# A change to a kernel

A Trainium2 kernel in Tile. Each change is traced through the code before it is run; then its result is given, and at the end why.

## The inputs

From the reference program:

~~~python
D_MODEL = 1024
BATCH = 1
SEQ = 1024
DEPTH = 1
GRID_W = 64
N_ATT_HEADS = 8
ATT_HEAD_DIM = 64
D_ATT = N_ATT_HEADS * ATT_HEAD_DIM
WIN_H_MAX = 8
WIN_W = 16
Q_BLOCK_W = 16
KV_BLOCK_W = Q_BLOCK_W + WIN_W
N_COL_BLOCKS = GRID_W // Q_BLOCK_W
D_REC = D_MODEL
N_REC_BLOCKS = 16
REC_BLOCK = D_REC // N_REC_BLOCKS
CONV_W = 4
LRU_C = 8.0
N_DIR = 2
D_FF = 4 * D_MODEL
EPS = 1e-6
D_IN = 3 * D_ATT + 2 * D_REC + 2 * D_MODEL
SPLITS = [int(v) for v in np.cumsum([D_ATT, D_ATT, D_ATT, D_REC, D_REC, D_MODEL])]
kernel_name = "hybrid_natten_rglru_gated_encoder"
_drawn_inputs = setup_inputs
def setup_inputs(seed: int = 0) -> dict:
    key = jax.random.key(seed)
    ks = jax.random.split(key, 20)
    f32 = jnp.float32
    nrm = lambda k, shape, fan_in: jax.random.normal(k, shape, f32) * (fan_in ** -0.5)
    x = jax.random.normal(ks[0], (BATCH, SEQ, D_MODEL), f32)
    ln1_g = 1.0 + 0.05 * jax.random.normal(ks[1], (DEPTH, D_MODEL), f32)
    w_in = nrm(ks[2], (DEPTH, D_MODEL, D_IN), D_MODEL)
    b_in = 0.02 * jax.random.normal(ks[3], (DEPTH, D_IN), f32)
    rpb = 0.02 * jax.random.normal(ks[4], (DEPTH, N_ATT_HEADS, 2 * WIN_H_MAX - 1, 2 * WIN_W - 1), f32)
    w_att_o = nrm(ks[5], (DEPTH, D_ATT, D_MODEL), D_ATT)
    conv_w = nrm(ks[6], (DEPTH, CONV_W, D_REC), CONV_W)
    conv_b = 0.02 * jax.random.normal(ks[7], (DEPTH, D_REC), f32)
    w_rg_a = nrm(ks[8], (DEPTH, N_DIR, N_REC_BLOCKS, REC_BLOCK, REC_BLOCK), REC_BLOCK)
    b_rg_a = 0.02 * jax.random.normal(ks[9], (DEPTH, N_DIR, D_REC), f32)
    w_rg_i = nrm(ks[10], (DEPTH, N_DIR, N_REC_BLOCKS, REC_BLOCK, REC_BLOCK), REC_BLOCK)
    b_rg_i = 0.02 * jax.random.normal(ks[11], (DEPTH, N_DIR, D_REC), f32)
    a_c = jax.random.uniform(ks[12], (DEPTH, N_DIR, D_REC), f32, 0.9, 0.999)
    a0 = a_c ** (1.0 / LRU_C)
    lru_lambda = jnp.log(a0) - jnp.log1p(-a0)
    w_rec_o = nrm(ks[13], (DEPTH, D_REC, D_MODEL), D_REC)
    w_out = nrm(ks[14], (DEPTH, D_MODEL, D_MODEL), D_MODEL)
    ln2_g = 1.0 + 0.05 * jax.random.normal(ks[15], (DEPTH, D_MODEL), f32)
    w_ff1 = nrm(ks[16], (DEPTH, D_MODEL, D_FF), D_MODEL)
    w_ff2 = nrm(ks[17], (DEPTH, D_FF, D_MODEL), D_FF)
    lnf_g = 1.0 + 0.05 * jax.random.normal(ks[18], (D_MODEL,), f32)
    return {"x": x, "ln1_g": ln1_g, "w_in": w_in, "b_in": b_in, "rpb": rpb,
            "w_att_o": w_att_o, "conv_w": conv_w, "conv_b": conv_b,
            "w_rg_a": w_rg_a, "b_rg_a": b_rg_a, "w_rg_i": w_rg_i, "b_rg_i": b_rg_i,
            "lru_lambda": lru_lambda, "w_rec_o": w_rec_o, "w_out": w_out,
            "ln2_g": ln2_g, "w_ff1": w_ff1, "w_ff2": w_ff2, "lnf_g": lnf_g}
def setup_inputs(seed=0):
    import zlib
    import numpy as np
    out = dict(_drawn_inputs(seed))
    spreads = {}
    factors = {'rpb': 37.053, 'b_rg_a': 34.065, 'b_rg_i': 25.203}
    for name, (base, spread) in spreads.items():
        noise = np.random.default_rng([zlib.crc32(name.encode()), seed]).standard_normal(out[name].shape)
        drawn = base * np.exp(spread * noise) if base else spread * noise
        out[name] = __import__('jax').numpy.asarray(drawn.astype(out[name].dtype))
    for name, factor in factors.items():
        out[name] = (out[name] * factor).astype(out[name].dtype)
    return out
~~~

## The kernel

This version passes the check below. Parts that the changes do not touch are left out, as marked.

~~~python
import numpy as np
import concourse.bass as bass
from concourse import mybir
from concourse.masks import make_identity
F32 = mybir.dt.float32
F32R = mybir.dt.float32r
AF = mybir.ActivationFunctionType
ALU = mybir.AluOpType
AX = mybir.AxisListType
P = 128
S = 1024
D = 1024
KD = 8
# ... lines 14 to 21 left out
for _name, _w in (("g1", 8), ("g2", 8), ("bq", 4), ("bk", 4), ("bu", 8), ("by", 8),
                  ("bga", 8), ("bgr", 8), ("cw", 32), ("cb", 8), ("ba", 16), ("bi", 16), ("lam", 16)):
    PC[_name] = _n
    _n += _w
NPRM = _n
ROW_START = [min(max(r - 4, 0), 8) for r in range(16)]
COL_START = [0, 8, 24, 32]
BASE = [0, 4]
def emit(tc, x, prm, wst, wv, wg, watt, wrec, wout, wff1, wff2, tb, bv, lnf, out):
    nc = tc.nc
    pe, act, dve, pool, sp = nc.tensor, nc.scalar, nc.vector, nc.gpsimd, nc.sync
    from contextlib import ExitStack
# ... lines 34 to 45 stand in the diff
            return f"{s}_{uid[0]}"
        def T(name, dt=F32, shape=(P, 1024)):
# ... lines 48 to 53 stand in the diff
            return sm.tile([P, 1], F32, tag="s", name=nm(name))
        def PM():
            return pm.tile([P, 1024], F32, tag="m", name=nm("pm"))
        def PA():
            return pa.tile([P, 512], F32, tag="p", name=nm("pa"))
        main = []
        side = []
        def M(fn):
            main.append(fn)
            return len(main) - 1
        def SD(pos, fn):
            side.append((pos, len(side), fn))
        class Obj:
            pass
# ... lines 68 to 81 stand in the diff
            SD(use - lead[0], dma)
            SD(use - lead[1], hi)
            SD(use - lead[2], lo)
            return o
        ident = cp.tile([P, P], F32, name="ident")
        pr = cp.tile([P, NPRM], F32, name="pr")
        bvb = cp.tile([P, 512], F32, name="bvb")
        epst = cp.tile([P, 1], F32, name="epst")
        bq8 = cp.tile([P, 4], F32, name="bq8")
        spp = cp.tile([P, 16], F32, name="spp")
        spn = cp.tile([P, 16], F32, name="spn")
        def col(name, j):
            c = PC[name] + j
# ... lines 95 to 101 stand in the diff
            t1 = cp.tile([P, 16], F32, name="sp1")
            t2 = cp.tile([P, 16], F32, name="sp2")
            t3 = cp.tile([P, 16], F32, name="sp3")
            dve.tensor_scalar(t0, lam, -1.0, None, ALU.mult)
            dve.tensor_tensor(t1, t0, lam, ALU.max)
            act.activation(t2, t1, AF.Exp, scale=-1.0)
            dve.tensor_scalar(t1, t2, 2.0, None, ALU.add)
# ... lines 109 to 112 left out
            for kk in range(8, -1, -1):
                dve.tensor_mul(t3, t3, t2)
                dve.tensor_scalar(t3, t3, 1.0 / (2 * kk + 1), None, ALU.add)
            dve.tensor_mul(t3, t3, t1)
            dve.tensor_scalar(t0, t0, 0.0, None, ALU.max)
            dve.scalar_tensor_tensor(t0, t3, 2.0, t0, ALU.mult, ALU.add)
# ... lines 119 to 130 stand in the diff
            dve.tensor_scalar(u, u, -0.5, 1.5, ALU.mult, ALU.add)
            dve.tensor_mul(r, r, u)
            return r
        class Half:
            def __init__(self, name):
                self.name = name
                self.t = {}
            def alloc(self, b):
                for part in ("h", "l"):
                    for kk in range(4):
                        self.t[part, b, kk] = T(self.name + part, F32R, (P, 2, 512))
            def at(self, part, k, a, n):
                return self.t[part, a // 512, k // 2][:, k % 2, a % 512:a % 512 + n]
        class Full:
            def __init__(self, objs):
                self.objs = objs
            def at(self, part, k, a, n):
                o = self.objs[k]
                return (o.hi if part == "h" else o.lo)[:, a:a + n]
        def put_T(objs, src, t, gname):
            for b in range(2):
                pt = PA()
                for c in range(4):
                    k = b * 4 + c
                    pe.transpose(pt[:, c * P:(c + 1) * P], src[:, k * P:(k + 1) * P], ident)
                for c in range(4):
                    k = b * 4 + c
                    g = col(gname, k)
                    pp = pt[:, c * P:(c + 1) * P]
                    hi = objs.at("h", k, t * P, P)
                    lo = objs.at("l", k, t * P, P)
                    act.activation(hi, pp, AF.Copy, scale=g)
# ... lines 163 to 178 stand in the diff
            wvj.append(o)
            def dma(i=i, o=o):
                o.st = T("ws", F32, (P, 2, 512))
                sp.dma_start(o.st, wv[i])
            def sp_(o=o):
                o.hi = T("wh", F32R, (P, 2, 512))
# ... lines 185 to 201 stand in the diff
                        o.ps = PM()
                    ps = o.ps[:, :512]
                    for k in (2 * q, 2 * q + 1):
                        w = wvj[q]
                        lh = hT.at("h", k, t * P, P)
                        ll = hT.at("l", k, t * P, P)
                        pe.matmul(ps, lh, w.hi[:, k % 2, :], start=(k == 0), stop=False)
                        pe.matmul(ps, lh, w.lo[:, k % 2, :], start=False, stop=False)
                        pe.matmul(ps, ll, w.hi[:, k % 2, :], start=False, stop=(k == 7))
                    if q == 3:
                        if t % 2 == 0:
                            vsb[t // 2] = T("v", F32, (P, 2, 512))
                        dve.tensor_add(vsb[t // 2][:, t % 2, :], ps, bvb)
                return run
# ... lines 216 to 218 left out
        V = [[None, None] for _ in range(4)]
        def gather_v(g):
            for b in range(2):
                V[g][b] = T("V", F32, (P, 2, 512))
            for n in range(4):
                for rr in range(4):
                    t = rr // 2
                    p0 = (rr % 2) * 64 + COL_START[n]
                    sp.dma_start(V[g][n // 2][rr * 32:(rr + 1) * 32, n % 2, :], vsb[g][p0:p0 + 32, t, :])
        for g in range(4):
            SD(8 * g + 9, lambda g=g: gather_v(g))
        def tprod(w, objs, kk=KD, wsel=None):
            o = Obj()
            for k in range(kk):
                def run(k=k):
                    if k == 0:
                        o.ps = PM()
                    wh = w.hi if wsel is None else w.hi[:, wsel]
                    wl = w.lo if wsel is None else w.lo[:, wsel]
                    for b in range(2):
                        c = slice(b * 512, (b + 1) * 512)
                        pe.matmul(o.ps[:, c], wh[:, k, :], objs.at("h", k, b * 512, 512), start=(k == 0), stop=False)
                    for b in range(2):
                        c = slice(b * 512, (b + 1) * 512)
                        pe.matmul(o.ps[:, c], wh[:, k, :], objs.at("l", k, b * 512, 512), start=False, stop=False)
                    for b in range(2):
                        c = slice(b * 512, (b + 1) * 512)
                        pe.matmul(o.ps[:, c], wl[:, k, :], objs.at("h", k, b * 512, 512), start=False, stop=(k == kk - 1))
                o.last = M(run)
            return o
        def here():
            return len(main)
# ... lines 251 to 253 left out
        kend = []
        for m in range(4):
            w = wjob(wst[m], (P, 8, P), here())
            o = tprod(w, hT)
            def evq(m=m, o=o):
                qT[m] = T("q")
                for hf in range(2):
                    c = slice(hf * 512, (hf + 1) * 512)
                    act.activation(qT[m][:, c].rearrange("p (n r c) -> p r n c", r=8, c=16),
                                   o.ps[:, c].rearrange("p (r n c) -> p r n c", n=4, c=16),
                                   AF.Identity, bias=bq8[:, m:m + 1], scale=0.125)
            SD(o.last + 0.1, evq)
            w = wjob(wst[4 + m], (P, 8, P), here())
            o = tprod(w, hT)
            def evk(m=m, o=o):
                kT[m] = T("k")
# ... lines 270 to 276 stand in the diff
                Bt[hf] = T6("B", F32, (P, 4, 384))
# ... lines 278 to 283 stand in the diff
                d0 = (rs - r + 7) * 32
                c0 = (rs - BASE[hf]) * 32
                sp.dma_start(Bt[hf][r8 * 16:(r8 + 1) * 16, :, c0:c0 + 256],
                             tb[h, :, :, d0:d0 + 256].rearrange("n c f -> c n f"))
        tiles = []
        for m in range(4):
            i = 0
            for hd in range(2):
# ... lines 292 to 298 stand in the diff
            q0 = o.hf * 512 + o.n * P
            qs = qT[o.m][o.hd * DH:(o.hd + 1) * DH, q0:q0 + P]
            k3 = kT[o.m][o.hd * DH:(o.hd + 1) * DH].rearrange("p (r c) -> p r c", c=GW)
            ps = PA()
            pe.matmul(ps[:, :384], qs, k3[:, BASE[o.hf]:BASE[o.hf] + 12, COL_START[o.n]:COL_START[o.n] + 32],
                      start=True, stop=True)
            o.t = A("t")
            o.mx = s1("mx")
            dve.tensor_tensor_reduce(out=o.t, in0=ps[:, :384], in1=Bt[o.hf][:, o.n, :], scale=-1.0,
                                     scalar=BIG, op0=ALU.add, op1=ALU.min, accum_out=o.mx)
            o.p = A("p")
            o.sum = s1("sum")
            act.activation(o.p, o.t, AF.Exp, bias=o.mx, scale=-1.0, accum_out=o.sum)
        def a_norm(o):
            r = s1("rs")
            dve.reciprocal(r, o.sum)
            dve.tensor_scalar(o.p, o.p, r, None, ALU.mult)
        def a_tr(o):
            pt = PA()
# ... lines 318 to 320 left out
            act.activation(o.pt, pt[:, :384], AF.Copy)
        avb = {}
        def a_av(o):
            if o.n == 0:
                avb[0] = PA()
            ps = avb[0]
            h = 2 * o.m + o.hd
            for b in range(3):
                g = b + o.hf
                pe.matmul(ps[o.hd * DH:(o.hd + 1) * DH, o.n * P:(o.n + 1) * P],
                          V[g][o.n // 2][:, o.n % 2, h * DH:(h + 1) * DH],
                          o.pt[:, b * P:(b + 1) * P], start=(b == 0), stop=(b == 2))
            if o.n == 3:
                if o.hd == 0 and o.hf == 0:
                    att[o.m] = T("att")
                dst = att[o.m][o.hd * DH:(o.hd + 1) * DH, o.hf * 512:(o.hf + 1) * 512]
                dve.tensor_copy(dst.rearrange("p (r n c) -> p r n c", n=4, c=16),
                                ps[o.hd * DH:(o.hd + 1) * DH, :].rearrange("p (n r c) -> p r n c", r=8, c=16))
        nt = len(tiles)
        for s in range(nt):
            o = tiles[s]
            if o.n == 0:
                h = 2 * o.m + o.hd
                if h == 0:
                    SD(o.pos - 12, lambda h=h, hf=o.hf: b_load(h, hf))
                else:
                    SD(tiles[s - 8].pos + 3.6, lambda h=h, hf=o.hf: b_load(h, hf))
            SD(o.pos, lambda o=o: a_qk(o))
            nxt = [tiles[s + d].pos if s + d < nt else tiles[-1].pos + (s + d - nt + 1) for d in range(4)]
# ... lines 350 to 372 stand in the diff
                    else:
# ... lines 374 to 438 stand in the diff
            aT[k].hi = T("ah", F32R)
            aT[k].lo = T("al", F32R)
# ... lines 441 to 447 stand in the diff
            o = tprod(w, hT)
            def evga(o=o, j=j):
                mt[j] = T("m")
                act.activation(mt[j], o.ps, AF.Sigmoid, bias=col("bga", j), scale=1.0)
            SD(o.last + 0.1, evga)
            if j % 2 == 0:
                wa = wjob(watt[j // 2], (P, 2, 4, P), here())
            o = tprod(wa, Full(aT), 4, j % 2)
            def evya(o=o, j=j):
                dve.tensor_mul(mt[j], o.ps, mt[j])
            SD(o.last + 0.1, evya)
        sg = [None] * 8
        for j in range(8):
# ... lines 461 to 467 stand in the diff
        rT = [Obj() for _ in range(8)]
        def rec_split(k):
            rT[k].hi = T("rh", F32R)
            rT[k].lo = T("rl", F32R)
# ... lines 472 to 487 stand in the diff
        WO = here()
# ... lines 489 to 498 stand in the diff
        def wo_run(c, t, ks, o):
# ... lines 500 to 507 stand in the diff
                pe.matmul(o.ps, ll, w.hi[:, k % 2, :], start=False, stop=(k == 7))
# ... lines 509 to 525 stand in the diff
                    for t in ts_:
                        for ks in ((0, 1), (2, 3), (4, 5)):
                            M(lambda c=c, t=t, ks=ks, o=os_[t]: wo_run(c, t, ks, o))
                    for t in ts_:
                        i = M(lambda c=c, t=t, o=os_[t]: wo_run(c, t, (6, 7), o))
                        SD(i + 0.1, lambda c=c, t=t, o=os_[t]: wo_ev(c, t, o))
                else:
                    for t in ts_:
                        for ks in ((0, 1), (2, 3), (4, 5), (6, 7)):
                            i = M(lambda c=c, t=t, ks=ks, o=os_[t]: wo_run(c, t, ks, o))
                        SD(i + 0.1, lambda c=c, t=t, o=os_[t]: wo_ev(c, t, o))
                        if c == 1:
# ... lines 538 to 545 stand in the diff
            ws = [wjob(wff1[c], (P, 8, P), here() + 8 * i) for i, c in enumerate(cs)]
            os_ = [Obj() for _ in cs]
            def run(w, o, k, b):
                if k == 0 and b == 0:
                    o.ps = PM()
                cc = slice(b * 512, (b + 1) * 512)
                pe.matmul(o.ps[:, cc], w.hi[:, k, :], h2.at("h", k, b * 512, 512), start=(k == 0), stop=False)
                pe.matmul(o.ps[:, cc], w.hi[:, k, :], h2.at("l", k, b * 512, 512), start=False, stop=False)
                pe.matmul(o.ps[:, cc], w.lo[:, k, :], h2.at("h", k, b * 512, 512), start=False, stop=(k == 7))
            if len(cs) == 2:
                order = [(i, b) for b in range(2) for i in range(2)]
            else:
                order = [(0, 0), (0, 1)]
            for i, b in order:
                for k in range(0, 8, 2):
                    def two(i=i, b=b, k=k):
                        run(ws[i], os_[i], k, b)
                        run(ws[i], os_[i], k + 1, b)
                    last = M(two)
                if b == 1:
                    def ev(o=os_[i], c=cs[i]):
                        t = T("rl")
                        r = rr[c]
                        act.activation(t, o.ps, AF.Relu)
                        act.activation(t, t, AF.Square)
                        r.hi = T("fh", F32R)
                        r.lo = T("fl", F32R)
                        dve.tensor_copy(r.hi, t)
# ... lines 574 to 619 stand in the diff
            fn()
def pack(inp):
    f = np.ascontiguousarray
    w_in = inp["w_in"][0]
    def vec(v):
        return np.asarray(v).reshape(-1, P).T
# ... lines 626 to 630 left out
    prm = f(np.concatenate(cols, axis=1))
    def stat(w):
        k, m = w.shape[0] // P, w.shape[1] // P
        return w.reshape(k, P, m, P).transpose(2, 1, 0, 3)
    wst = f(stat(np.concatenate([w_in[:, 0:1024], w_in[:, 1536:5632]], axis=1)))
    wv = f(w_in[:, 1024:1536].reshape(4, 2, P, 512).transpose(0, 2, 1, 3))
    wg = np.zeros((4, P, 2, 4, P), np.float32)
    for ty, nme in enumerate(("w_rg_a", "w_rg_i")):
        w = inp[nme][0]
        for d in range(2):
            for j in range(8):
                for b in range(2):
                    wg[j // 2, b * 64:(b + 1) * 64, j % 2, ty * 2 + d, b * 64:(b + 1) * 64] = w[d, 2 * j + b]
# ... lines 644 to 646 left out
    wo = inp["w_out"][0]
    wout = f(wo.reshape(4, 2, P, 2, 512).transpose(3, 0, 2, 1, 4))
    wff1 = f(stat(inp["w_ff1"][0]))
    wff2 = f(inp["w_ff2"][0])
# ... lines 651 to 678 left out
~~~

## The check

Each version is built for the chip and then run in the instruction-level simulator with its race detector on. The run must end, and the outputs must be finite and agree with the reference within bounds. A version can fail by a data race, a semaphore race, a deadlock, NaN or inf, wrong values, a read of memory that it has not written, or a refusal by the build. The simulator fills memory that was never written with NaN and refuses most reads of bytes that still belong to an earlier tile. Tile gives a tile its slot at its first write; tiles of one tag take their slots in the order in which the code first writes them, while other ready work may be reordered; a deadlock over slots is found when the kernel is built.

## Change 1, to the kernel above

~~~diff
--- before.py
+++ after.py
@@ -34,12 +34,14 @@
     with ExitStack() as ctx:
         cp = ctx.enter_context(tc.tile_pool(name="cp", bufs=1))
         tp = ctx.enter_context(tc.tile_pool(name="tp", bufs=NSLOT))
-        bp = ctx.enter_context(tc.tile_pool(name="bp", bufs=2))
-        ap = ctx.enter_context(tc.tile_pool(name="ap", bufs=7))
         sm = ctx.enter_context(tc.tile_pool(name="sm", bufs=12))
+        late = ctx.enter_context(ExitStack())
+        early = late.enter_context(ExitStack())
+        bp = early.enter_context(tc.tile_pool(name="bp", bufs=2))
+        ap = early.enter_context(tc.tile_pool(name="ap", bufs=7))
+        rp = [None]
         pm = ctx.enter_context(tc.tile_pool(name="pm", bufs=2, space=bass.MemoryType.PSUM))
         pa = ctx.enter_context(tc.tile_pool(name="pa", bufs=4, space=bass.MemoryType.PSUM))
-        ctx.enter_context(tc.manual_schedule())
         uid = [0]
         def nm(s):
             uid[0] += 1
@@ -48,6 +50,13 @@
             return tp.tile(list(shape), dt, tag="t", name=nm(name))
         def T6(name, dt=F32, shape=(P, 1024)):
             return bp.tile(list(shape), dt, tag="b", name=nm(name))
+        def swap_pools():
+            early.close()
+            rp[0] = late.enter_context(tc.tile_pool(name="rp", bufs=5))
+        def R5(name):
+            if rp[0] is None:
+                return T(name)
+            return rp[0].tile([P, 1024], F32, tag="r", name=nm(name))
         def A(name, dt=F32):
             return ap.tile([P, 384], dt, tag="a", name=nm(name))
         def s1(name):
@@ -68,14 +77,26 @@
         def split(dst_hi, dst_lo, src):
             act.activation(dst_hi, src, AF.Copy)
             dve.tensor_sub(dst_lo, src, dst_hi)
-        def wjob(src, shape, use, lead=(22.0, 9.3, 9.0)):
+        tab = [None]
+        def tact(*a, **kw):
+            if tab[0] is None:
+                i = act.activation(*a, **kw)
+            else:
+                with tc.issue_after(tab[0]):
+                    i = act.activation(*a, **kw)
+            tab[0] = i.ins if hasattr(i, "ins") else i
+            return i
+        def wjob(src, shape, use, lead=(22.0, 9.3, 9.0), on_dve=False):
             o = Obj()
             def dma():
                 o.st = T("ws", F32, shape)
                 sp.dma_start(o.st, src)
             def hi():
                 o.hi = T("wh", F32R, shape)
-                act.activation(o.hi, o.st, AF.Copy)
+                if on_dve:
+                    dve.tensor_copy(o.hi, o.st)
+                else:
+                    act.activation(o.hi, o.st, AF.Copy)
             def lo():
                 o.lo = T("wl", F32R, shape)
                 dve.tensor_sub(o.lo, o.st, o.hi)
@@ -95,7 +116,7 @@
             return pr[:, c:c + 1]
         make_identity(nc, ident)
         dve.memset(epst, EPS)
-        sp.dma_start(pr, prm)
+        SD(-98, lambda: sp.dma_start(pr, prm))
         def softplus():
             lam = pr[:, PC["lam"]:PC["lam"] + 16]
             t0 = cp.tile([P, 16], F32, name="sp0")
@@ -119,12 +140,10 @@
             dve.tensor_scalar(spp, t0, 8.0, None, ALU.mult)
             dve.tensor_scalar(spn, t0, -8.0, None, ALU.mult)
             dve.tensor_scalar(bq8, pr[:, PC["bq"]:PC["bq"] + 4], 0.125, None, ALU.mult)
-        def rstd_chain(ss):
+        def rstd_chain(ss, s):
             a = s1("na")
-            s = s1("ns")
             r = s1("nr")
             u = s1("nu")
-            act.activation(s, ss, AF.Sqrt, bias=epst, scale=1.0 / D)
             dve.tensor_scalar(a, ss, 1.0 / D, EPS, ALU.mult, ALU.add)
             dve.reciprocal(r, s)
             dve.tensor_scalar(u, r, r, a, ALU.mult, ALU.mult)
@@ -163,16 +182,22 @@
                     dve.scalar_tensor_tensor(lo, pp, g, hi, ALU.mult, ALU.subtract)
         hT = Half("hT")
         xt = [None] * 8
+        xdma = [None]
         def load_x(t):
             xt[t] = T("x")
-            sp.dma_start(xt[t], x[t * P:(t + 1) * P, :])
-        def norm1(t):
-            ss = s1("ss")
-            h = T("h")
-            act.activation(h, xt[t], AF.Square, accum_out=ss)
-            r = rstd_chain(ss)
-            dve.tensor_scalar(h, xt[t], r, None, ALU.mult)
-            xt[t] = h
+            xdma[0] = sp.dma_start(xt[t], x[t * P:(t + 1) * P, :]).ins
+        nrm = [Obj() for _ in range(8)]
+        def norm1_a(t):
+            o = nrm[t]
+            o.ss = s1("ss")
+            o.h = T("h")
+            act.activation(o.h, xt[t], AF.Square, accum_out=o.ss)
+            o.s = s1("ns")
+            act.activation(o.s, o.ss, AF.Sqrt, bias=epst, scale=1.0 / D)
+        def norm1_b(t):
+            o = nrm[t]
+            r = rstd_chain(o.ss, o.s)
+            dve.tensor_scalar(o.h, xt[t], r, None, ALU.mult)
         wvj = []
         for i in range(4):
             o = Obj()
@@ -185,17 +210,19 @@
                 o.lo = T("wl", F32R, (P, 2, 512))
                 split(o.hi, o.lo, o.st)
             SD(-90 + i, dma)
-            SD(-7 + i, sp_)
+            SD((-9, -6, -2.4, -2.3)[i], sp_)
         SD(-99, lambda: load_x(0))
-        SD(-89.5, lambda: sp.dma_start(bvb, bv.unsqueeze(0).broadcast_to((P, 512))))
+        SD(-86.5, lambda: sp.dma_start(bvb, bv.unsqueeze(0).broadcast_to((P, 512))))
         for t in range(1, 8):
-            SD(-80 + t if t < 3 else 4 * (t - 3) - 6, lambda t=t: load_x(t))
+            SD((-89.5, -88.5, -86.8)[t - 1] if t < 4 else 4 * (t - 5) - 4, lambda t=t: load_x(t))
         SD(-20, lambda: hT.alloc(0))
         SD(10, lambda: hT.alloc(1))
+        for t in range(8):
+            SD(4 * (t - 3) + 1.5, lambda t=t: norm1_a(t))
+            SD(4 * (t - 2) + 2.5, lambda t=t: norm1_b(t))
+            SD(4 * (t - 1) + 0.5, lambda t=t: put_T(hT, nrm[t].h, t, "g1"))
         vsb = [None] * 4
         for t in range(8):
-            SD(4 * (t - 1) - 4.5, lambda t=t: norm1(t))
-            SD(4 * (t - 1) - 0.5, lambda t=t: put_T(hT, xt[t], t, "g1"))
             def vq(t=t, o=Obj()):
                 def run(q):
                     if q == 0:
@@ -270,7 +297,7 @@
                 act.activation(kT[m], o.ps, AF.Identity, bias=col("bk", m), scale=1.0)
             SD(o.last + 0.1, evk)
             kend.append(o.last)
-        SD(kend[0] - 20, softplus)
+        SD(kend[0] - 12, softplus)
         Bt = [None, None]
         def b_init():
             for hf in range(2):
@@ -278,6 +305,9 @@
                 pool.memset(Bt[hf], NEG)
         SD(-5, b_init)
         def b_load(h, hf):
+            with tc.issue_after(xdma[0]):
+                b_load_(h, hf)
+        def b_load_(h, hf):
             for r8 in range(8):
                 r = hf * 8 + r8
                 rs = ROW_START[r]
@@ -292,7 +322,7 @@
                 for hf in range(2):
                     for n in range(4):
                         o = Obj()
-                        o.m, o.hd, o.hf, o.n, o.pos = m, hd, hf, n, kend[m] + 2.5 + i
+                        o.m, o.hd, o.hf, o.n, o.pos = m, hd, hf, n, kend[m] + 2.5 + i * (0.6 if m == 3 else 1.0)
                         tiles.append(o)
                         i += 1
         def a_qk(o):
@@ -350,23 +380,41 @@
             SD(nxt[1] + 0.1, lambda o=o: a_norm(o))
             SD(nxt[2] + 0.2, lambda o=o: a_tr(o))
             SD(nxt[3] + 0.3, lambda o=o: a_av(o))
-        att_end = tiles[-1].pos + 3.5
+        SD(tiles[-1].pos + 4.5, swap_pools)
         rec = [None] * 8
         wgj = [None] * 4
+        us, ys = {}, {}
+        def utask(j):
+            w = wjob(wst[8 + j], (P, 8, P), here(), (20.0, 14.0, 13.7), True)
+            us[j] = tprod(w, hT)
+        def ytask(j):
+            w = wjob(wst[16 + j], (P, 8, P), here(), (20.0, 14.0, 13.7), True)
+            ys[j] = o = tprod(w, hT)
+            def ev():
+                o.y = R5("y")
+                dve.tensor_scalar(o.y, o.ps, col("by", j), None, ALU.add)
+            SD(o.last + 0.1, ev)
         for j in range(8):
-            U = here()
-            w = wjob(wst[8 + j], (P, 8, P), U)
-            ou = tprod(w, hT)
-            w = wjob(wst[16 + j], (P, 8, P), here())
-            oy = tprod(w, hT)
+            if j == 0:
+                utask(0)
+            U = us[j].last - 7
+            if j < 7:
+                utask(j + 1)
+            ytask(j)
+            ou, oy = us[j], ys[j]
             if j % 2 == 0:
-                wgj[j // 2] = wjob(wg[j // 2], (P, 2, 4, P), U + 12, (22.0, 7.3, 7.0))
+                wgj[j // 2] = wjob(wg[j // 2], (P, 2, 4, P), U + 11, (22.0, 6.3, 6.0), True)
             R = Obj()
-            def conv(R=R, ou=ou, j=j):
-                u = T("u")
-                R.uc = T("uc")
-                act.activation(u, ou.ps, AF.Identity, bias=col("bu", j), scale=1.0)
-                act.activation(R.uc, u, AF.Identity, bias=col("cb", j), scale=col("cw", 16 + j))
+            base = U + 7.1
+            def at(us, fn, base=base):
+                SD(base + us / 1.6, fn)
+            def uev(R=R, ou=ou, j=j):
+                R.u = R5("u")
+                act.activation(R.u, ou.ps, AF.Identity, bias=col("bu", j), scale=1.0)
+            def conv(R=R, j=j):
+                R.uc = R5("uc")
+                u = R.u
+                dve.tensor_scalar(R.uc, u, col("cw", 16 + j), col("cb", j), ALU.mult, ALU.add)
                 for jj, sh in ((0, -2), (1, -1), (3, 1)):
                     if sh < 0:
                         d_, s_ = slice(-sh, S), slice(0, S + sh)
@@ -374,65 +422,80 @@
                         d_, s_ = slice(0, S - sh), slice(sh, S)
                     dve.scalar_tensor_tensor(R.uc[:, d_], u[:, s_], col("cw", jj * 8 + j), R.uc[:, d_],
                                              ALU.mult, ALU.add)
-            SD(U + 7.1, conv)
             def ucs(R=R):
                 R.hi = T("uh", F32R)
                 R.lo = T("ul", F32R)
-                split(R.hi, R.lo, R.uc)
-            SD(U + 10, ucs)
+                dve.tensor_copy(R.hi, R.uc)
+                dve.tensor_sub(R.lo, R.uc, R.hi)
             R.g = {}
+            def gate_pe(ty, d, R=R, j=j):
+                w = wgj[j // 2]
+                wh = w.hi[:, j % 2, ty * 2 + d, :]
+                wl = w.lo[:, j % 2, ty * 2 + d, :]
+                pss = R.g[ty, d] = [PA(), PA()]
+                for b in range(2):
+                    pe.matmul(pss[b], wh, R.hi[:, b * 512:(b + 1) * 512], start=True, stop=False)
+                for b in range(2):
+                    pe.matmul(pss[b], wh, R.lo[:, b * 512:(b + 1) * 512], start=False, stop=False)
+                for b in range(2):
+                    pe.matmul(pss[b], wl, R.hi[:, b * 512:(b + 1) * 512], start=False, stop=True)
+            def gate_act(ty, d, R=R, j=j):
+                pss = R.g[ty, d]
+                g = R.g[ty, d] = T("g")
+                for b in range(2):
+                    tact(g[:, b * 512:(b + 1) * 512], pss[b], AF.Sigmoid,
+                                   bias=col("ba" if ty == 0 else "bi", d * 8 + j), scale=1.0)
+            def tanh(d, R=R, j=j):
+                R.th[d] = T("th")
+                tact(R.th[d], R.g[0, d], AF.Tanh, scale=spp[:, d * 8 + j:d * 8 + j + 1])
+            def iu(d, R=R):
+                pool.tensor_tensor(R.g[1, d], R.g[1, d], R.uc, ALU.mult)
+            def exp(d, R=R, j=j):
+                tact(R.g[0, d], R.g[0, d], AF.Exp, scale=spn[:, d * 8 + j:d * 8 + j + 1])
+            def sq(d, R=R):
+                R.sq[d] = T("sq")
+                act.activation(R.sq[d], R.g[0, d], AF.Square)
+            def m2(d, R=R):
+                dve.scalar_tensor_tensor(R.th[d], R.sq[d], 1.0, R.th[d], ALU.add, ALU.mult)
+            def sqrt(d, R=R):
+                tact(R.th[d], R.th[d], AF.Sqrt)
+            def gelu(R=R, oy=oy, j=j):
+                R.ge = oy.y
+                tact(R.ge, oy.y, AF.Gelu_apprx_tanh)
+            def scan(d, R=R):
+                bx = R.g[1, d]
+                dve.tensor_mul(bx, bx, R.th[d])
+                st = slice(None) if d == 0 else slice(None, None, -1)
+                dve.tensor_tensor_scan(bx[:, st], R.g[0, d][:, st], bx[:, st], 0.0, ALU.mult, ALU.add)
+            def hsum(R=R, j=j):
+                rec[j] = R.g[1, 0]
+                pool.tensor_tensor(rec[j], R.g[1, 0], R.g[1, 1], ALU.add)
+            def rmul(R=R, j=j):
+                dve.tensor_mul(rec[j], rec[j], R.ge)
+            R.th, R.sq = {}, {}
+            at(0, uev)
+            at(1.0, conv)
+            at(5.0, ucs)
             for gi, (ty, d) in enumerate(((0, 0), (1, 0), (0, 1), (1, 1))):
-                def gate(R=R, j=j, ty=ty, d=d):
-                    w = wgj[j // 2]
-                    wh = w.hi[:, j % 2, ty * 2 + d, :]
-                    wl = w.lo[:, j % 2, ty * 2 + d, :]
-                    g = T("g")
-                    R.g[ty, d] = g
-                    pss = [PA(), PA()]
-                    for b in range(2):
-                        pe.matmul(pss[b], wh, R.hi[:, b * 512:(b + 1) * 512], start=True, stop=False)
-                    for b in range(2):
-                        pe.matmul(pss[b], wh, R.lo[:, b * 512:(b + 1) * 512], start=False, stop=False)
-                    for b in range(2):
-                        pe.matmul(pss[b], wl, R.hi[:, b * 512:(b + 1) * 512], start=False, stop=True)
-                    for b in range(2):
-                        act.activation(g[:, b * 512:(b + 1) * 512], pss[b], AF.Sigmoid,
-                                       bias=col("ba" if ty == 0 else "bi", d * 8 + j), scale=1.0)
-                SD(U + 12 + gi, gate)
-            def tanhs(R=R, j=j):
-                R.th = [T("th"), T("th")]
-                for d in range(2):
-                    act.activation(R.th[d], R.g[0, d], AF.Tanh, scale=spp[:, d * 8 + j:d * 8 + j + 1])
-                    dve.tensor_mul(R.g[1, d], R.g[1, d], R.uc)
-            SD(U + 15.5, tanhs)
-            def exps(R=R, j=j):
-                R.sq = [T("sq"), T("sq")]
-                for d in range(2):
-                    act.activation(R.g[0, d], R.g[0, d], AF.Exp, scale=spn[:, d * 8 + j:d * 8 + j + 1])
-                for d in range(2):
-                    act.activation(R.sq[d], R.g[0, d], AF.Square)
-                    dve.scalar_tensor_tensor(R.th[d], R.sq[d], 1.0, R.th[d], ALU.add, ALU.mult)
-            SD(U + 17, exps)
-            def sqrts(R=R):
-                for d in range(2):
-                    act.activation(R.th[d], R.th[d], AF.Sqrt)
-            SD(U + 19, sqrts)
-            def gelu(R=R, oy=oy, j=j):
-                R.ge = T("ge")
-                act.activation(R.ge, oy.ps, AF.Gelu_apprx_tanh, bias=col("by", j), scale=1.0)
-            SD(U + 20.5, gelu)
-            def scans(R=R, j=j):
-                for d in range(2):
-                    bx = R.g[1, d]
-                    dve.tensor_mul(bx, bx, R.th[d])
-                    if d == 0:
-                        dve.tensor_tensor_scan(bx, R.g[0, d], bx, 0.0, ALU.mult, ALU.add)
-                    else:
-                        dve.tensor_tensor_scan(bx[:, ::-1], R.g[0, d][:, ::-1], bx[:, ::-1], 0.0, ALU.mult, ALU.add)
-                rec[j] = R.g[1, 0]
-                dve.tensor_add(rec[j], R.g[1, 0], R.g[1, 1])
-                dve.tensor_mul(rec[j], rec[j], R.ge)
-            SD(U + 20.6, scans)
+                at(7.5 + 2.5 * gi, lambda ty=ty, d=d, f=gate_pe: f(ty, d))
+                at(9.3 + 2.5 * gi, lambda ty=ty, d=d, f=gate_act: f(ty, d))
+            at(13.0, lambda f=iu: f(0))
+            at(17.8, lambda f=iu: f(1))
+            at(17.9, lambda f=tanh: f(0))
+            at(18.0, lambda f=tanh: f(1))
+            at(20.0, lambda f=exp: f(0))
+            at(20.1, lambda f=exp: f(1))
+            at(22.5, lambda f=sq: f(0))
+            at(22.6, lambda f=sq: f(1))
+            SD(max(base + 26.0 / 1.6, oy.last + 0.6), gelu)
+            at(25.5, lambda f=m2: f(0))
+            at(27.8, lambda f=m2: f(1))
+            at(28.2, lambda f=sqrt: f(0))
+            at(29.0, lambda f=sqrt: f(1))
+            at(29.8, lambda f=scan: f(0))
+            at(31.5, lambda f=scan: f(1))
+            at(33.5, hsum)
+            SD(max(base + 36 / 1.6, oy.last + 1.5), rmul)
         RE = here()
         aT = [Obj() for _ in range(4)]
         def att_split(k):
@@ -441,7 +504,7 @@
             split(aT[k].hi, aT[k].lo, att[k])
         mt = [None] * 8
         for j in range(8):
-            w = wjob(wst[24 + j], (P, 8, P), here())
+            w = wjob(wst[24 + j], (P, 8, P), here(), (22.0, 12.3, 12.0), on_dve=j < 2)
             if j == 0:
                 for k in range(4):
                     SD(here() + 2 + k, lambda k=k: att_split(k))
@@ -461,7 +524,7 @@
             w = wjob(wst[32 + j], (P, 8, P), here())
             o = tprod(w, hT)
             def evgr(o=o, j=j):
-                sg[j] = T6("sg") if j < 2 else T("sg")
+                sg[j] = R5("sg") if j < 3 else T("sg")
                 act.activation(sg[j], o.ps, AF.Sigmoid, bias=col("bgr", j), scale=1.0)
             SD(o.last + 0.1, evgr)
         RO = here()
@@ -472,16 +535,17 @@
             split(rT[k].hi, rT[k].lo, rec[k])
         for k in range(8):
             SD(RO - 8 + k + 0.2, lambda k=k: rec_split(k))
-        mx = [Obj() for _ in range(8)]
+        mx = Half("mx")
+        SD(RO + 7.05, lambda: mx.alloc(0))
+        SD(RO + 7.06, lambda: mx.alloc(1))
         for j in range(8):
             w = wjob(wrec[j], (P, 8, P), here())
             o = tprod(w, Full(rT))
             def evyr(o=o, j=j):
                 dve.tensor_mul(sg[j], o.ps, sg[j])
                 dve.tensor_add(mt[j], sg[j], mt[j])
-                mx[j].hi = T("mh", F32R)
-                mx[j].lo = T("ml", F32R)
-                split(mx[j].hi, mx[j].lo, mt[j])
+                for b in range(2):
+                    split(mx.at("h", j, b * 512, 512), mx.at("l", j, b * 512, 512), mt[j][:, b * 512:(b + 1) * 512])
             SD(o.last + 0.1, evyr)
         x1 = [None] * 8
         h2 = Half("h2")
@@ -489,10 +553,10 @@
         wo = [[None] * 4 for _ in range(2)]
         for c in range(2):
             for q in range(4):
-                use = WO + c * 32
-                wo[c][q] = wjob(wout[c, q], (P, 2, 512), use,
-                                (16.0 - 2 * q, 8.3 - 2 * q, 8.0 - 2 * q) if c == 0 else
-                                (24.0 - 5 * q, 16.3 - 5 * q, 16.0 - 5 * q))
+                if c == 0:
+                    wo[c][q] = wjob(wout[c, q], (P, 2, 512), WO, (16.0 - 2 * q, 8.3 - 2 * q, 8.0 - 2 * q))
+                else:
+                    wo[c][q] = wjob(wout[c, q], (P, 2, 512), WO + 16, (16.0 - 2 * q, 12.3 - 2 * q, 12.0 - 2 * q))
         def load_x1(t):
             x1[t] = T("x1")
             sp.dma_start(x1[t], x[t * P:(t + 1) * P, :])
@@ -500,8 +564,8 @@
             if ks[0] == 0:
                 o.ps = PA()
             for k in ks:
-                lh = mx[k].hi[:, t * P:(t + 1) * P]
-                ll = mx[k].lo[:, t * P:(t + 1) * P]
+                lh = mx.at("h", k, t * P, P)
+                ll = mx.at("l", k, t * P, P)
                 w = wo[c][k // 2]
                 pe.matmul(o.ps, lh, w.hi[:, k % 2, :], start=(k == 0), stop=False)
                 pe.matmul(o.ps, lh, w.lo[:, k % 2, :], start=False, stop=False)
@@ -509,17 +573,20 @@
         def wo_ev(c, t, o):
             cs = slice(c * 512, (c + 1) * 512)
             dve.tensor_add(x1[t][:, cs], o.ps, x1[t][:, cs])
-        def norm2(t, o):
-            ss = s1("ss")
-            o.h = T6("h2")
-            act.activation(o.h, x1[t], AF.Square, accum_out=ss)
-            r = rstd_chain(ss)
+        def norm2_a(t, o):
+            o.ss = s1("ss")
+            o.h = R5("h2")
+            act.activation(o.h, x1[t], AF.Square, accum_out=o.ss)
+            o.s = s1("ns")
+            act.activation(o.s, o.ss, AF.Sqrt, bias=epst, scale=1.0 / D)
+        def norm2_b(t, o):
+            r = rstd_chain(o.ss, o.s)
             dve.tensor_scalar(o.h, x1[t], r, None, ALU.mult)
-        for c in range(2):
-            for t in range(8):
-                if c == 0:
-                    SD(here() - 6, lambda t=t: load_x1(t))
-            for tg in range(2):
+        for t in range(4):
+            SD(WO - 4 + t, lambda t=t: load_x1(t))
+            SD(WO + 24 + t, lambda t=t: load_x1(4 + t))
+        for tg in range(2):
+            for c in range(2):
                 ts_ = range(tg * 4, tg * 4 + 4)
                 os_ = {t: Obj() for t in ts_}
                 if c == 0 and tg == 0:
@@ -538,8 +605,9 @@
                             if t % 4 == 0:
                                 SD(i + 0.5, lambda t=t: h2.alloc(t // 4))
                             oo = Obj()
-                            SD(i + 1.1, lambda t=t, oo=oo: norm2(t, oo))
-                            SD(i + 5.1, lambda t=t, oo=oo: put_T(h2, oo.h, t, "g2"))
+                            SD(i + 0.6, lambda t=t, oo=oo: norm2_a(t, oo))
+                            SD(i + 1.4, lambda t=t, oo=oo: norm2_b(t, oo))
+                            SD(i + 3.2, lambda t=t, oo=oo: put_T(h2, oo.h, t, "g2"))
         rr = [Obj() for _ in range(32)]
         w2 = [None] * 32
         def ff1(cs):
@@ -574,46 +642,57 @@
                         dve.tensor_sub(r.lo, t, r.hi)
                     SD(last + 0.1, ev)
         fin = Obj()
-        def ff2(e):
+        def ff2(ks, last):
             st = here()
-            for q in range(2):
-                k = 2 * e + q
-                w2[k] = wjob(wff2[k * P:(k + 1) * P, :], (P, 1024), st, (22.0 - 4 * q, 8.6 - 4 * q, 8.3 - 4 * q))
+            nk = len(ks)
+            for q in range(nk):
+                k = ks[q]
+                w2[k] = wjob(wff2[k * P:(k + 1) * P, :], (P, 1024), st,
+                             (22.0 - 4 * q, 8.6 - 4 * q, 8.3 - 4 * q) if q < 2 else
+                             (22.0 - 4 * q, 8.6 - 2 * q, 8.3 - 2 * q))
             for t in range(8):
                 for c in range(2):
-                    def run(t=t, c=c, e=e):
+                    def run(t=t, c=c):
                         ps = PA()
                         cs = slice(c * 512, (c + 1) * 512)
-                        for q in range(2):
-                            k = 2 * e + q
+                        for q in range(nk):
+                            k = ks[q]
                             lh = rr[k].hi[:, t * P:(t + 1) * P]
                             ll = rr[k].lo[:, t * P:(t + 1) * P]
                             pe.matmul(ps, lh, w2[k].hi[:, cs], start=(q == 0), stop=False)
                             pe.matmul(ps, lh, w2[k].lo[:, cs], start=False, stop=False)
-                            pe.matmul(ps, ll, w2[k].hi[:, cs], start=False, stop=(q == 1))
+                            pe.matmul(ps, ll, w2[k].hi[:, cs], start=False, stop=(q == nk - 1))
                         dve.tensor_add(x1[t][:, cs], ps, x1[t][:, cs])
                     i = M(run)
-                if e == 15:
-                    def final(t=t):
-                        ss = s1("ss")
-                        h = T("fo")
-                        act.activation(h, x1[t], AF.Square, accum_out=ss)
-                        r = rstd_chain(ss)
-                        dve.scalar_tensor_tensor(h, x1[t], r, fin.g, ALU.mult, ALU.mult)
-                        sp.dma_start(out[t * P:(t + 1) * P, :], h)
-                    SD(i + 0.5, final)
+                if last:
+                    o = Obj()
+                    def final_a(t=t, o=o):
+                        o.ss = s1("ss")
+                        o.h = T("fo")
+                        act.activation(o.h, x1[t], AF.Square, accum_out=o.ss)
+                        o.s = s1("ns")
+                        act.activation(o.s, o.ss, AF.Sqrt, bias=epst, scale=1.0 / D)
+                    def final_b(t=t, o=o):
+                        r = rstd_chain(o.ss, o.s)
+                        for c in range(2):
+                            cs = slice(c * 512, (c + 1) * 512)
+                            dve.scalar_tensor_tensor(o.h[:, cs], x1[t][:, cs], r, fin.g[:, cs], ALU.mult, ALU.mult)
+                            sp.dma_start(out[t * P:(t + 1) * P, cs], o.h[:, cs])
+                    SD(i + 0.2, final_a)
+                    SD(i + 0.6, final_b)
         def load_lnf():
-            fin.g = T6("lnf")
+            fin.g = R5("lnf")
             sp.dma_start(fin.g, lnf.unsqueeze(0).broadcast_to((P, D)))
         ff1([0, 1])
         ff1([2])
-        for e in range(16):
-            ff2(e)
+        for e in range(14):
+            ff2([2 * e, 2 * e + 1], False)
             if e == 10:
                 SD(here(), load_lnf)
             for c in (2 * e + 3, 2 * e + 4):
-                if c < 32:
-                    ff1([c])
+                ff1([c])
+        ff1([31])
+        ff2([28, 29, 30, 31], True)
         items = [(float(i), -1, fn) for i, fn in enumerate(main)] + side
         items.sort(key=lambda z: (z[0], z[1]))
         for _, _, fn in items:
~~~

### Trace

1. Hunks in order.
- Pools: `bp` (tag b, 2 slots) and `ap` (tag a, 7) move into `early`, inside `late`; `pm`, `pa` stay on `ctx`; `tc.manual_schedule()` is removed.
- `swap_pools` closes `early` and opens `rp` (tag r, 5 slots of [128,1024] fp32); `R5` uses tag t before the swap.
- `tact` chains ScalarE table ops; `wjob` gains `on_dve`.
- `pr` DMA moves to position -98.
- Sqrt leaves `rstd_chain`; norm1, norm2, final split into a/b; `xdma` records the last x load.
- New positions for wv split, `bvb`, `load_x`, `put_T`, `softplus`; `b_load` under `issue_after`; m=3 tiles spaced 0.6.
- Recurrent block cut into `at(...)` pieces; u, uc, y on `R5`; `iu`, `hsum` on GpSimd; gates use tag p.
- `sg[0..2]` on `R5`; `mx` becomes a `Half`; wo loop order is tg then c; `ff2` takes lists; `fin.g` on `R5`.

2. Positions. The v tasks are taken as 32 main items (scheduling lines left out; `4 * (t - 1)` fits). Each m adds 16, so `kend` = 47, 63, 79, 95. m=3 tiles run 97.5 to 106.5; the last `a_av` is at 106.5+3+0.3 = 109.8; `swap_pools` at 111. All uses of tags a and b are traced before the close.

3. Opening order. `load_x`: t=0 at -99, t=1..3 near -89, t=4..7 at -8, -4, 0, 4. `norm1_a(t)` at 4t-10.5: t=4 gives 5.5, t=7 gives 17.5, each after its load. `norm1_b` at 4t-5.5, `put_T` at 4t-3.5; t=4 gives 12.5, after `hT.alloc(1)` at 10; vq(t) starts at 4t. The wv splits at -9, -6, -2.4, -2.3 precede main item 0. `pr` at -98 precedes `put_T(0)` at -3.5. `softplus` at 35 writes `bq8`, first read by `evq(0)` at 39.1. The first `b_load` is at 37.5, so `xdma[0]` is set.

4. Tag s, 12 slots: each norm holds ss, s, a, r, u, and two norms overlap, 10 at most. Attention starts at 49.5, after norm1 ends.

5. Recurrent order. Main: u0 96-103, u1 104-111, y0 112-119, u2 120-127, y1 128-135; u6 184-191, u7 200-207, y6 208-215, y7 216-223. `U` = 96, 104, 120, ..., 200; `base` = 103.1, 111.1, 127.1, ..., 207.1. For j=0: `wgj` hi at 100.7, lo 101, `ucs` 106.2, first `gate_pe` 107.8, last `gate_act` 113.6, `tanh` 114.3, `exp` 115.6 after it, y written 119.1, `gelu` max(119.35, 119.6), `rmul` 125.6. For j=7: y at 223.1, `gelu` 223.6, `rmul` 229.6. Each read follows its writer.

6. Tag m, 2 slots. u0 is drained by `uev(0)` at 103.1, u1 by `uev(1)` at 111.1, y0 takes u0's slot at 112 and drains at 119.1, u2 takes u1's at 120. Last: u7 drained 207.1, y6 215.1, y7 223.1. Never more than two live.

7. Tag p, 4 slots, during the overlap with attention. The last `avb` is taken at tile 12's `a_av`, 106.5+0.3 = 106.8, freed at 109.8. `gate_pe(0,0)` takes two at 107.8, read at 108.9. `a_tr` of the last tile at 108.7 takes the fourth and its ScalarE copy frees it. `gate_pe(1,0)` at 109.35 reuses the pair. Peak is four; every wait is on an earlier-traced reader.

8. Tag r, 5 slots. u0, uc0 (103.1, 103.7) fall before the swap, on tag t. For j≥1: u_j lives base to base+0.6; uc_j to `iu(1)` at base+11.1; y_j from 16j+119.1 to `rmul`. At 127.7: u2, uc2 live, uc1 ended 122.2, y0 ended 125.6. y1 lives 135.1 to max(133.6, 136.5). Peak three. Later `sg[0..2]` hold three slots until `evyr(0..2)`; `h2` norms take at most two; `fin.g` one. Bytes: released 2×6144 + 7×1536 = 23040 per partition, new 5×4096 = 20480, so `rp` fits in the freed room.

9. Does closing `early` before `pm`, `pa` break pool nesting? `bp`, `ap` are the last SBUF pools opened and `sm` was moved ahead of them; `pm`, `pa` are PSUM. SBUF order stays last-in first-out, and `late` closes `rp` before `sm`. `uev(1)` at 111.1 first writes `rp` bytes once held by attention tiles; the release of those tiles depends on all accessors, which Tile tracks.

10. Tag t pressure: `NSLOT` is left out, so no total can be formed. Changes: u, uc, ge, three sg leave the tag; `mx` is 16 tiles as before, but first writes arrive sooner. `evyr(0)` writes h/l for both b (4 tiles) instead of 2, each even j adds 4, the same 16 by j=6 against 14 before. Meanwhile hT's 16 tiles are freed at RO. In wo, tg=0 finishes with `mx` b=0 (8 tiles) before `h2` b=1 is needed, which lowers the peak. The final `ff2` holds four rr pairs and four w2 pairs with hT, mx gone and h2 freed after `ff1([31])`.

11. wo. tg0,c0 items WO..WO+15; c=1 starts WO+16; its hi/lo for q=0..3 at WO+3.7..WO+10. `load_x1(0..3)` precede `wo_ev` at WO+12.1; t=4..7 load at WO+24..27, first used WO+35.1. `norm2_a` follows `wo_ev(1,t)`; c=0 for that tg is earlier. `put_T(h2, t=7)` lands 3.2 items into ff1, whose first b=1 item is the ninth. `mx.at("h", k, t*P, P)` picks b = t//4, column (t%4)·128, matching `evyr`.

12. ff. `ff1` covers 0,1,2, then 3..30 for e=0..13, then 31. `ff2` covers 0..27 and 28..31. `rr[31]` is written at last+0.1, before the first run. w2[31]: DMA st-10, hi st-2.6, lo st-2.3. One group of 12 matmuls, `start=(q == 0)`, `stop=(q == nk - 1)`. Final halves write disjoint output columns.

13. Operand legality. GpSimd `iu` and `hsum` touch only SBUF tiles g, uc; the Trainium skill's PSUM page bars GpSimd from PSUM, and none is used. y's `tensor_scalar` has one PSUM input. `conv` uses two fp32 pointer scalars, as the Trainium skill's DVE scalar-operand page requires one dtype. DVE `tensor_copy` into F32R is the form already used for `r.hi`, with `lo` as the remainder. Values: u·cw+cb, gelu(y+by) and 1−a² = tanh·(1+a²) are unchanged.

14. `tact` and `issue_after` edges point only to earlier-traced instructions on the same engine, so they add no cycle against trace order. Dropping manual scheduling permits reordering, with first writes per tag kept in code order.

15. Weighing. No certain fault appears. Possible ones, in order: a slot deadlock on tag t at build under the unseen `NSLOT`; a refusal over the pool swap. The riskiest new access is `uev(1)` writing `rp` over attention bytes, closed by `SD(tiles[-1].pos + 4.5, swap_pools)` at 111 following the last `a_av` at 109.8. The forecast is a pass.

Verdict before the run: it passes the check (chance of passing: 66 in 100).

### Result

The version passed the check.

## Why change 1 passed

A near version deadlocked:

~~~text
DeadlockException: Deadlock detected!
Tile u_617_2523 (needed by I-2524, InstActivation from kernel.py::399) is waiting for a slot of tag 'b' of pool 'bp' (bufs=2); all of that tag's slots are held by B_31_143, B_32_145.
Tile pm_712_2825 (needed by I-2826, InstMatmult from kernel.py::256) is waiting for a slot of tag 'm' of pool 'pm' (bufs=2); all of that tag's slots are held by pm_554_2307, pm_629_2554.
If the tiles on a line above must be live at the same time, raise bufs= for their tag or give some of them another tag.
  line 740, in kernel: with _tile.TileContext(nc) as tc:
~~~

From that version to this one (the hunks that bear on the fault; 9 others are left out):

~~~diff
--- before.py
+++ after.py
@@ -35,7 +35,10 @@
         cp = ctx.enter_context(tc.tile_pool(name="cp", bufs=1))
         tp = ctx.enter_context(tc.tile_pool(name="tp", bufs=NSLOT))
-        bp = ctx.enter_context(tc.tile_pool(name="bp", bufs=2))
-        ap = ctx.enter_context(tc.tile_pool(name="ap", bufs=7))
         sm = ctx.enter_context(tc.tile_pool(name="sm", bufs=12))
+        late = ctx.enter_context(ExitStack())
+        early = late.enter_context(ExitStack())
+        bp = early.enter_context(tc.tile_pool(name="bp", bufs=2))
+        ap = early.enter_context(tc.tile_pool(name="ap", bufs=7))
+        rp = [None]
         pm = ctx.enter_context(tc.tile_pool(name="pm", bufs=2, space=bass.MemoryType.PSUM))
         pa = ctx.enter_context(tc.tile_pool(name="pa", bufs=4, space=bass.MemoryType.PSUM))
@@ -48,4 +51,11 @@
         def T6(name, dt=F32, shape=(P, 1024)):
             return bp.tile(list(shape), dt, tag="b", name=nm(name))
+        def swap_pools():
+            early.close()
+            rp[0] = late.enter_context(tc.tile_pool(name="rp", bufs=5))
+        def R5(name):
+            if rp[0] is None:
+                return T(name)
+            return rp[0].tile([P, 1024], F32, tag="r", name=nm(name))
         def A(name, dt=F32):
             return ap.tile([P, 384], dt, tag="a", name=nm(name))
@@ -309,5 +323,5 @@
                     for n in range(4):
                         o = Obj()
-                        o.m, o.hd, o.hf, o.n, o.pos = m, hd, hf, n, kend[m] + 2.5 + i
+                        o.m, o.hd, o.hf, o.n, o.pos = m, hd, hf, n, kend[m] + 2.5 + i * (0.6 if m == 3 else 1.0)
                         tiles.append(o)
                         i += 1
@@ -367,16 +381,16 @@
             SD(nxt[2] + 0.2, lambda o=o: a_tr(o))
             SD(nxt[3] + 0.3, lambda o=o: a_av(o))
-        att_end = tiles[-1].pos + 3.5
+        SD(tiles[-1].pos + 4.5, swap_pools)
         rec = [None] * 8
         wgj = [None] * 4
         us, ys = {}, {}
         def utask(j):
-            w = wjob(wst[8 + j], (P, 8, P), here(), (15.0, 8.3, 8.0), True)
+            w = wjob(wst[8 + j], (P, 8, P), here(), (20.0, 14.0, 13.7), True)
             us[j] = tprod(w, hT)
         def ytask(j):
-            w = wjob(wst[16 + j], (P, 8, P), here(), (15.0, 8.3, 8.0), True)
+            w = wjob(wst[16 + j], (P, 8, P), here(), (20.0, 14.0, 13.7), True)
             ys[j] = o = tprod(w, hT)
             def ev():
-                o.y = T("y")
+                o.y = R5("y")
                 dve.tensor_scalar(o.y, o.ps, col("by", j), None, ALU.add)
             SD(o.last + 0.1, ev)
@@ -396,8 +410,8 @@
                 SD(base + us / 1.6, fn)
             def uev(R=R, ou=ou, j=j):
-                R.u = T6("u")
+                R.u = R5("u")
                 act.activation(R.u, ou.ps, AF.Identity, bias=col("bu", j), scale=1.0)
             def conv(R=R, j=j):
-                R.uc = T6("uc")
+                R.uc = R5("uc")
                 u = R.u
                 dve.tensor_scalar(R.uc, u, col("cw", 16 + j), col("cb", j), ALU.mult, ALU.add)
~~~

The riskiest place is slot allocation for `R.u` and `R.uc` while attention is still being traced. The near version wrote `R.u = T6("u")` and `R.uc = T6("uc")` on tag 'b' (bufs=2). Both of those slots belong to `Bt[0]` and `Bt[1]` from `b_init` until the last `a_qk` that reads each.

There the m=3 tiles were spaced 1.0, positions 97.5 to 112.5. `uev(0)` at 103.1 therefore asked for a slot while the later `a_qk` reads of both `B` tiles were still ahead. The message shows u_617_2523 waiting on B_31_143 and B_32_145, and a matmul waiting for tag 'm'. One held `pm` slot is likely u0's, drained only by `uev(0)`. The loop likely closes through those later `a_qk` instructions, whose first writes on tag 'p' come after that of `gate_pe(0,0)` at 107.8, which needs u0 and uc0; the message does not name that link.

This version takes u and uc from `R5`. `if rp[0] is None: return T(name)` puts u0 and uc0 on tag 't'. Later ones go to `rp` (bufs=5), opened by `swap_pools` at 111, after the last `a_av` at 109.8. The 0.6 spacing is what puts that swap before `uev(1)` at 111.1.

The rule comes from the message and the code: a first write must not wait for a slot whose holder has readers traced after it, when those readers are themselves held behind that write. The chip was not run.

The trace in hindsight. Step 8 decided it: u0 and uc0 fall on tag 't' before the swap, later u, uc and y on tag 'r', never more than the five slots. Step 2 fixed the swap at 111 after the last `a_av` at 109.8. Two steps hold false details that do not change the verdict. Step 8's own lifetimes give u, uc and y a peak of two on tag 'r'; three is reached only by `sg[0..2]`, and its `16j+119.1` fails for y7, which is written at 223.1 as step 5 says. Step 10 says that three sg leave tag 't', but `sg[0]` and `sg[1]` were on `T6` before, so only `sg[2]` leaves it, and u0 and uc0 stay on it.

Step 2's 32 v items rested on left-out lines. Step 10 could not total tag 't' without `NSLOT`. Step 9 guessed how Tile treats the nested pool close and the reuse of attention bytes by `rp`. The pass settles both doubts of step 15 for the build and simulator: no slot deadlock on tag 't', no refusal over the swap. It settles nothing about the chip.

To carry over. When a change puts a short-lived tile on a tag whose few slots are held by long-lived tiles, compare the position of its first write with the last traced reader of each holder. When a pool is closed and another opened mid-kernel, check that the swap comes after the last use of the old tags.
